# Re-staggered start of the triangular-inverse pipeline, with later slots for the last value convolution and the value/key transposes

A Trainium2 kernel in raw Bass, reviewed for correctness before it was run.

## The reference

~~~python
import math
import jax, jax.numpy as jnp
from jax import lax
import numpy as np
D_MODEL = 1024
BATCH = 1
SEQ = 512
DEPTH = 1
MIX_WIDTH = D_MODEL
ATTN_WIDTH = D_MODEL // 2
GDN_WIDTH = MIX_WIDTH - ATTN_WIDTH
DIFF_HEAD_DIM = 128
DIFF_QK_DIM = DIFF_HEAD_DIM // 2
DIFF_HEADS = ATTN_WIDTH // DIFF_HEAD_DIM
ATTN_BLOCK = 128
GDN_HEAD_DIM = 128
GDN_HEADS = GDN_WIDTH // GDN_HEAD_DIM
CONV_WIDTH = 4
GDN_CHUNK = 64
IN_COLS = 3 * ATTN_WIDTH + 4 * GDN_WIDTH + 2 * GDN_HEADS
N_KEYS = 128
N_EXPERTS = N_KEYS * N_KEYS
PEER_HEADS = 8
PEER_TOPK = 16
PEER_KEY_DIM = 256
PEER_HALF = PEER_KEY_DIM // 2
PEER_BLOCK = 128
MOD_CHUNKS = 6
NORM_EPS = 1e-6
NEG_INF = -1e30
kernel_name = "hymba_diffattn_gdn_peer_layer"
def rms_norm(x, gain):
    xf = x.astype(jnp.float32)
    y = xf * lax.rsqrt(jnp.mean(xf * xf, axis=-1, keepdims=True) + NORM_EPS)
    return (y * gain.astype(jnp.float32)).astype(x.dtype)
def l2_norm(x):
    xf = x.astype(jnp.float32)
    return (xf * lax.rsqrt(jnp.sum(xf * xf, axis=-1, keepdims=True) + NORM_EPS)).astype(x.dtype)
def causal_depthwise_conv(x, w):
    C = x.shape[-1]
    return lax.conv_general_dilated(
        x, w[:, None, :].astype(x.dtype), window_strides=(1,),
        padding=[(CONV_WIDTH - 1, 0)], dimension_numbers=("NWC", "WIO", "NWC"),
        feature_group_count=C)
def diff_attention(q, k, v, lam):
    S = q.shape[1]
    H = DIFF_HEADS
    scale = DIFF_QK_DIM ** -0.5
    slopes = 2.0 ** (-8.0 * jnp.arange(1, H + 1, dtype=jnp.float32) / H)
    outs = []
    for blk in range(S // ATTN_BLOCK):
        q0 = blk * ATTN_BLOCK
        kv_len = q0 + ATTN_BLOCK
        qb = q[:, q0:kv_len]
        kb = k[:, :kv_len]
        vb = v[:, :kv_len]
        s = jnp.einsum("bqhmd,bkhmd->bhmqk", qb, kb).astype(jnp.float32) * scale
        rel = (q0 + jnp.arange(ATTN_BLOCK))[:, None] - jnp.arange(kv_len)[None, :]
        bias = jnp.where(rel >= 0, -slopes[:, None, None] * rel, NEG_INF)
        p = jax.nn.softmax(s + bias[None, :, None], axis=-1)
        pd = p[:, :, 0] - lam * p[:, :, 1]
        outs.append(jnp.einsum("bhqk,bkhd->bqhd", pd.astype(v.dtype), vb))
    return jnp.concatenate(outs, axis=1)
def gated_delta_rule_chunked(q, k, v, g, beta):
    out_dtype = v.dtype
    q, k, v, g, beta = (t.astype(jnp.float32) for t in (q, k, v, g, beta))
    B, H, S, dk = k.shape
    dv = v.shape[-1]
    C = GDN_CHUNK
    N = S // C
    q = q * (dk ** -0.5)
    def chunks(t):
        return t.reshape(B, H, N, C, *t.shape[3:])
    q, k, v, g, beta = (chunks(t) for t in (q, k, v, g, beta))
    g = jnp.cumsum(g, axis=-1)
    k_beta = k * beta[..., None]
    v_beta = v * beta[..., None]
    incl = jnp.tril(jnp.ones((C, C), dtype=bool))
    strict = jnp.tril(jnp.ones((C, C), dtype=bool), k=-1)
    gdiff = g[..., :, None] - g[..., None, :]
    decay = jnp.where(incl, jnp.exp(jnp.where(incl, gdiff, 0.0)), 0.0)
    L = jnp.where(strict, jnp.einsum("bhnid,bhnjd->bhnij", k_beta, k) * decay, 0.0)
    rhs = jnp.concatenate([v_beta, k_beta * jnp.exp(g)[..., None]], axis=-1)
    sol = lax.linalg.triangular_solve(L, rhs, left_side=True, lower=True, unit_diagonal=True)
    u, w = sol[..., :dv], sol[..., dv:]
    qk = jnp.einsum("bhnid,bhnjd->bhnij", q, k) * decay
    g_last = g[..., -1]
    def step(state, xs):
        q_c, k_c, u_c, w_c, g_c, gl_c, qk_c = xs
        v_new = u_c - jnp.einsum("bhik,bhkv->bhiv", w_c, state)
        o = (jnp.einsum("bhik,bhkv->bhiv", q_c * jnp.exp(g_c)[..., None], state)
             + jnp.einsum("bhij,bhjv->bhiv", qk_c, v_new))
        k_dec = k_c * jnp.exp(gl_c[..., None] - g_c)[..., None]
        state = state * jnp.exp(gl_c)[..., None, None] + jnp.einsum("bhik,bhiv->bhkv", k_dec, v_new)
        return state, o
    xs = tuple(jnp.moveaxis(t, 2, 0) for t in (q, k, u, w, g, g_last, qk))
    state0 = jnp.zeros((B, H, dk, dv), jnp.float32)
    _, o = lax.scan(step, state0, xs)
    o = jnp.moveaxis(o, 0, 2).reshape(B, H, S, dv)
    return o.astype(out_dtype)
def hybrid_mixer(h, w_in, conv_w, a_log, dt_bias, lambda_q1, lambda_k1, lambda_q2, lambda_k2,
                 attn_norm_gain, gdn_norm_gain, w_out, lambda_init):
    B, S, _ = h.shape
    A, G = ATTN_WIDTH, GDN_WIDTH
    proj = h @ w_in
    qa = proj[..., 0:A].reshape(B, S, DIFF_HEADS, 2, DIFF_QK_DIM)
    ka = proj[..., A:2 * A].reshape(B, S, DIFF_HEADS, 2, DIFF_QK_DIM)
    va = proj[..., 2 * A:3 * A].reshape(B, S, DIFF_HEADS, DIFF_HEAD_DIM)
    lam = (jnp.exp(jnp.sum(lambda_q1.astype(jnp.float32) * lambda_k1.astype(jnp.float32)))
           - jnp.exp(jnp.sum(lambda_q2.astype(jnp.float32) * lambda_k2.astype(jnp.float32)))
           + lambda_init)
    oa = diff_attention(qa, ka, va, lam)
    oa = rms_norm(oa, attn_norm_gain) * (1.0 - lambda_init)
    qkv = jax.nn.silu(causal_depthwise_conv(proj[..., 3 * A:3 * A + 3 * G], conv_w))
    qg = l2_norm(qkv[..., 0:G].reshape(B, S, GDN_HEADS, GDN_HEAD_DIM))
    kg = l2_norm(qkv[..., G:2 * G].reshape(B, S, GDN_HEADS, GDN_HEAD_DIM))
    vg = qkv[..., 2 * G:3 * G].reshape(B, S, GDN_HEADS, GDN_HEAD_DIM)
    z = proj[..., 3 * A + 3 * G:3 * A + 4 * G].reshape(B, S, GDN_HEADS, GDN_HEAD_DIM)
    b_lin = proj[..., 3 * A + 4 * G:3 * A + 4 * G + GDN_HEADS].astype(jnp.float32)
    a_lin = proj[..., 3 * A + 4 * G + GDN_HEADS:].astype(jnp.float32)
    beta = jax.nn.sigmoid(b_lin)
    g = -jnp.exp(a_log.astype(jnp.float32)) * jax.nn.softplus(a_lin + dt_bias.astype(jnp.float32))
    og = gated_delta_rule_chunked(
        qg.transpose(0, 2, 1, 3), kg.transpose(0, 2, 1, 3), vg.transpose(0, 2, 1, 3),
        g.transpose(0, 2, 1), beta.transpose(0, 2, 1))
    og = og.transpose(0, 2, 1, 3)
    og = rms_norm(og, gdn_norm_gain) * jax.nn.silu(z)
    y = jnp.concatenate([oa.reshape(B, S, A), og.reshape(B, S, G)], axis=-1)
    return y @ w_out
def peer_ffn(h, w_query, sub_keys, expert_down, expert_up):
    B, S, D = h.shape
    P = PEER_BLOCK
    K = PEER_TOPK
    blocks = h.reshape((B * S) // P, P, D)
    def block_fn(xb):
        q = (xb @ w_query).reshape(P, PEER_HEADS, 2, PEER_HALF)
        s = jnp.einsum("phcd,hcnd->phcn", q, sub_keys)
        s_top, i_top = lax.top_k(s, K)
        cand = s_top[:, :, 0, :, None] + s_top[:, :, 1, None, :]
        cand_idx = i_top[:, :, 0, :, None] * N_KEYS + i_top[:, :, 1, None, :]
        best, pos = lax.top_k(cand.reshape(P, PEER_HEADS, K * K), K)
        idx = jnp.take_along_axis(cand_idx.reshape(P, PEER_HEADS, K * K), pos, axis=-1)
        gates = jax.nn.softmax(best.astype(jnp.float32), axis=-1).astype(xb.dtype)
        idx = idx.reshape(P, PEER_HEADS * K)
        u = expert_down[idx]
        act = jax.nn.gelu(jnp.einsum("pd,ped->pe", xb, u), approximate=False)
        coef = gates.reshape(P, PEER_HEADS * K) * act
        return jnp.einsum("pe,ped->pd", coef, expert_up[idx])
    return lax.map(block_fn, blocks).reshape(B, S, D)
def setup_inputs(seed: int = 0) -> dict:
    key = jax.random.key(seed)
    ks = jax.random.split(key, 24)
    D = D_MODEL
    def nrm(k, shape, scale):
        return jax.random.normal(k, shape, jnp.float32) * scale
    dt = jnp.exp(jax.random.uniform(ks[10], (DEPTH, GDN_HEADS), jnp.float32,
                                    minval=math.log(1e-3), maxval=math.log(1e-1)))
    return {
        "x": nrm(ks[0], (BATCH, SEQ, D), 1.0),
        "c": nrm(ks[1], (BATCH, D), 1.0),
        "w_mod": nrm(ks[2], (DEPTH, D, MOD_CHUNKS * D), 0.5 * D ** -0.5),
        "b_mod": nrm(ks[3], (DEPTH, MOD_CHUNKS * D), 0.01),
        "pre_mix_gain": 1.0 + nrm(ks[4], (DEPTH, D), 0.02),
        "post_mix_gain": 1.0 + nrm(ks[5], (DEPTH, D), 0.02),
        "pre_ffn_gain": 1.0 + nrm(ks[6], (DEPTH, D), 0.02),
        "post_ffn_gain": 1.0 + nrm(ks[7], (DEPTH, D), 0.02),
        "w_in": nrm(ks[8], (DEPTH, D, IN_COLS), D ** -0.5),
        "conv_w": nrm(ks[9], (DEPTH, CONV_WIDTH, 3 * GDN_WIDTH), CONV_WIDTH ** -0.5),
        "a_log": jnp.log(jax.random.uniform(ks[11], (DEPTH, GDN_HEADS), jnp.float32,
                                             minval=1.0, maxval=16.0)),
        "dt_bias": dt + jnp.log(-jnp.expm1(-dt)),
        "lambda_q1": nrm(ks[12], (DEPTH, DIFF_QK_DIM), 0.1),
        "lambda_k1": nrm(ks[13], (DEPTH, DIFF_QK_DIM), 0.1),
        "lambda_q2": nrm(ks[14], (DEPTH, DIFF_QK_DIM), 0.1),
        "lambda_k2": nrm(ks[15], (DEPTH, DIFF_QK_DIM), 0.1),
        "attn_norm_gain": 1.0 + nrm(ks[16], (DEPTH, DIFF_HEAD_DIM), 0.02),
        "gdn_norm_gain": 1.0 + nrm(ks[17], (DEPTH, GDN_HEAD_DIM), 0.02),
        "w_out": nrm(ks[18], (DEPTH, MIX_WIDTH, D), MIX_WIDTH ** -0.5),
        "w_query": nrm(ks[19], (DEPTH, D, PEER_HEADS * PEER_KEY_DIM), D ** -0.5),
        "sub_keys": nrm(ks[20], (DEPTH, PEER_HEADS, 2, N_KEYS, PEER_HALF), PEER_HALF ** -0.5),
        "expert_down": nrm(ks[21], (DEPTH, N_EXPERTS, D), D ** -0.5),
        "expert_up": nrm(ks[22], (DEPTH, N_EXPERTS, D), D ** -0.5),
    }
def reference(x, c, w_mod, b_mod, pre_mix_gain, post_mix_gain, pre_ffn_gain, post_ffn_gain,
              w_in, conv_w, a_log, dt_bias, lambda_q1, lambda_k1, lambda_q2, lambda_k2,
              attn_norm_gain, gdn_norm_gain, w_out, w_query, sub_keys, expert_down, expert_up):
    for layer in range(DEPTH):
        mod = jax.nn.silu(c) @ w_mod[layer] + b_mod[layer]
        shift_m, scale_m, gate_m, shift_f, scale_f, gate_f = (
            m[:, None, :] for m in jnp.split(mod, MOD_CHUNKS, axis=-1))
        lambda_init = 0.8 - 0.6 * math.exp(-0.3 * layer)
        h = rms_norm(x, pre_mix_gain[layer]) * (1.0 + scale_m) + shift_m
        y = hybrid_mixer(h, w_in[layer], conv_w[layer], a_log[layer], dt_bias[layer],
                         lambda_q1[layer], lambda_k1[layer], lambda_q2[layer], lambda_k2[layer],
                         attn_norm_gain[layer], gdn_norm_gain[layer], w_out[layer], lambda_init)
        x = x + gate_m * rms_norm(y, post_mix_gain[layer])
        h = rms_norm(x, pre_ffn_gain[layer]) * (1.0 + scale_f) + shift_f
        y = peer_ffn(h, w_query[layer], sub_keys[layer], expert_down[layer], expert_up[layer])
        x = x + gate_f * rms_norm(y, post_ffn_gain[layer])
    return x
_drawn_inputs = setup_inputs
def setup_inputs(seed=0):
    import zlib
    import numpy as np
    out = dict(_drawn_inputs(seed))
    spreads = {}
    factors = {'post_ffn_gain': 8.0, 'lambda_q2': 4.591, 'gdn_norm_gain': 3.018}
    for name, (base, spread) in spreads.items():
        noise = np.random.default_rng([zlib.crc32(name.encode()), seed]).standard_normal(out[name].shape)
        drawn = base * np.exp(spread * noise) if base else spread * noise
        out[name] = __import__('jax').numpy.asarray(drawn.astype(out[name].dtype))
    for name, factor in factors.items():
        out[name] = (out[name] * factor).astype(out[name].dtype)
    return out
~~~

## The kernel before

This version passed the check below.

Parts that the change does not touch are left out, as marked.

~~~python
import math
from contextlib import ExitStack
import concourse.bass as bass
from concourse import mybir
F32 = mybir.dt.float32
F32R = mybir.dt.float32r
BF16 = mybir.dt.bfloat16
I32 = mybir.dt.int32
U32 = mybir.dt.uint32
ALU = mybir.AluOpType
ACT = mybir.ActivationFunctionType
AX_X = mybir.AxisListType.X
P = 128
D = 1024
SEQ = 512
KD = D // P
NB = SEQ // P
H = 4
HD = 128
QK = 64
CH = 128
NCH = SEQ // CH
CJ = 64
EPS = 1e-6
NEG = -1e30
LOG_FLOOR = -1e4
LOWEST = -3.4e38
LAMBDA_INIT = 0.8 - 0.6 * math.exp(0.0)
PH = 8
TOPK = 16
N_TILES = 128
T_VA, T_Z, T_KQ, T_GDN, T_OUT, T_QUERY = 0, 4, 8, 16, 28, 36
SLOT0 = T_KQ + 2
N_MOD = 48
T_DOWN = 52
T_UP = T_DOWN + N_TILES
T_ALL = T_UP + N_TILES
RAW = 4
SPLIT = 2
AHEAD = RAW + 2
WSLOT = 4
BEST = (3, 25, 57, 89)
NG = NB - 1
TD = NG * P
ROWS = 8
PICKS = PH * TOPK
APICK = 8
MGROUP = 16
DOWN_BANK = (6, 7, 4, 5)
GATE_TILE = 116
GATE_BANK = (4, 0)
ASQ_STEPS = (1, 4, 7, 8)
CELLS = N_TILES * P * TD
SGROUP = 8
FIRST_PACED, LAST_PACED = 7, 124
POOL_DOWN = 9
LAST = 2
EARLY = 32
GDN_ORDER = (4, 5, 6, 7, 0, 1, 2, 3, 8, 9, 10, 11)
WARM = 11
WARM_QUERY = 6
FINISH = (3, 0, 1, 2)
# ... lines 63 to 65 left out
def build(nc, x, c, mod_tiles, mod_bias_col, gain_cols, in_tiles,
          ba_w, conv_col, a_log, dt_bias, lambdas, head_gain_cols, out_tiles, query_tiles, keys_t,
          expert_tiles, out):
    act_dram = nc.dram_tensor("act_scratch", (N_TILES, P, SEQ), F32).ap()
    gate_flat = nc.dram_tensor("gate_scratch", (CELLS + NG * P * PICKS,), F32).ap()
    gate_dram = gate_flat[0:CELLS].rearrange("(n p t) -> n p t", n=N_TILES, p=P)
    x1_dram = nc.dram_tensor("x1_scratch", (NB, P, D), F32).ap()
    with ExitStack() as ctx:
        def sem(name):
            return ctx.enter_context(nc.semaphore(name))
# ... lines 76 to 123 left out
        TT = at("TT", [P, NB, 512], F32)
        PM = at("PM", [P, NB, 512], F32)
# ... lines 126 to 131 left out
        negm = at("negm", [P, 512], F32)
        wk = at("wk", [P, 4, 512], F32, t_base + 2 * 512 * 4)
        vbeta = at("vbeta", [P, NB, 512], F32, after_t)
        c_row = at("c_row", [P, D], F32, after_t + D * 4)
        masks = at("masks", [P, 10, P], F32)
        state = at("state", [P, 512], F32)
        vnew = at("vnew", [P, 512], F32)
        ones = at("ones", [P, P], F32, cursor[0] - 512 * 4)
        mrow = at("mrow", [P, 576], F32, cursor[0] + 3 * P * 4)
        gsm = at("gsm", [P, 288], F32)
        baw = at("baw", [P, KD, 8], F32)
        modcol = at("modcol", [P, 6, KD], F32)
        gcol = at("gcol", [P, 2, KD], F32)
        baT = at("baT", [8, SEQ], F32, kq + 2 * H * SEQ * 4 - SEQ * 4)
        baw_hi = at("baw_hi", [P, KD, 8], F32R, after_t + 2048)
        baw_lo = at("baw_lo", [P, KD, 8], F32R)
        xij = at("xij", [P, 2, P], I32, after_t)
        whi_x = at("whi_x", [P, 2, D // 2], F32R, k_at - 4 * SEQ * 4)
        wlo_x = at("wlo_x", [P, 2, D // 2], F32R)
        whi_y = at("whi_y", [P, 2, D // 2], F32R, k_at + 4 * SEQ * 4)
        wlo_y = at("wlo_y", [P, 2, D // 2], F32R)
        LT = at("LT", [P, NB, 512], F32, acts)
        LM = at("LM", [P, NB, 512], F32)
        QKT = at("QKT", [P, NB, 512], F32)
        wT = at("wT", [P, NB, 512], F32)
        egT = at("egT", [P, NB, 512], F32, cursor[0] - NB * 512 * 4)
        carried = vbeta[:, 0, :]
        E = vbeta
        v_copy = {10: state, 11: vnew}
        def out_weights(n):
            if n % 4 >= 2:
                return ((whi_x, wlo_x), (whi_y, wlo_y))[n % 4 - 2]
            return (whi[:, n % SPLIT, :].rearrange("p (a n) -> p a n", a=2),
                    wlo[:, n % SPLIT, :].rearrange("p (a n) -> p a n", a=2))
        def o_hi(k):
            return act_hi[:, k, :] if k < 4 else act_lo[:, k - 4, :]
        def o_lo(k):
            return act_hi[:, k + 4, :] if k < 4 else act_lo[:, k, :]
        M_NOT_AFTER, M_NOT_U, M_U, M_FIRST, MT = 0, 1, 2, 3, 4
        def mask4(m):
            return masks[:, m, :].unsqueeze(1).to_broadcast([P, H, P])
        def by_head(ap):
            return ap.rearrange("p (h n) -> p h n", h=H)
        conv_w = mrow[:, 0:48].rearrange("p (n j) -> p n j", n=12)
        hgain = mrow[:, 48:50]
        lam_in = mrow[:, 304:560]
        lam = mrow[:, 560:564]
        eps_t = small[:, 0:1]
        ssq = small[:, 4:8]
        rstd = small[:, 8:12]
        ssq2 = small[:, 32:40]
        asm = small[:, 40:52].rearrange("p (s v) -> p s v", s=2)
        rx = small[:, 56:60]
        G_BETA, G_Y, G_AY, G_SP, G_LNB, G_A, G_DEC, G_BEXP, G_LOG = range(9)
        G_C, G_B = G_Y, G_AY
        QK_STEPS = (6, 7, 8, 9)
        VK_STEPS = (10, 12, 14, 16)
        V_STEPS = (6, 7, 8, 9)
        CONV_STEPS = {10: (3, 4, 5), 11: (6, 7, 8)}
        CROW_STEPS = (1, 4, 5)
        CEXP_STEPS = (2, 3, 5, 6)
        SUMS_AT = 10
        ROW_BANK = (3, 4, 5, 2)
        GRAM_BANK = (6, 0, 3, 4)
        T1_BANK = (5, 2, 3, 4)
        def g16(i):
            return gsm[:, 16 * i:16 * i + 16]
        g_last = gsm[:, 144:160]
        sums = gsm[:, 216:264]
        cum, cum_last, k_sums, q_sums = (gsm[:, 216 + 16 * i:232 + 16 * i] for i in range(4))
        o_ms = gsm[:, 176:208]
        def heads(g0):
            return o_ms.rearrange("p (b g) -> p b g", b=NB)[:, :, g0:g0 + 4]
        alog4 = gsm[:, 208:212]
        dt4 = gsm[:, 212:216]
        bank = [ctx.enter_context(nc.psum_tensor(f"bank{i}", [P, 512], F32)) for i in range(8)]
        cursor[0] = phase
        S = at("S", [P, NB, 2 * PH, P], F32)
        keys = at("keys", [P, 2 * PH, P], F32)
        qTs = at("qTs", [P, 2, SEQ], F32)
        hfl2 = at("hfl2", [P, 4, SEQ], F32)
        modf = at("modf", [P, 8, D], F32, phase + 32 * 1024)
        zeros = at("zeros", [P, NB * SEQ], F32, kq)
        cursor[0] = phase + 64 * 1024
        whi4 = at("whi4", [P, WSLOT, D], F32R)
        wlo4 = at("wlo4", [P, WSLOT, D], F32R)
        late = cursor[0]
        aout = at("aout", [P, 2, SEQ], F32)
        cand = at("cand", [P, PH, 256], F32)
        match = at("match", [P, PH, TOPK, TOPK], BF16)
        topf = at("topf", [P, 2 * PH, TOPK], BF16)
        best = at("best", [P, PH, TOPK], F32)
        pos = at("pos", [P, P], U32)
        posi = at("posi", [P, P], U32)
        posf = at("posf", [P, P], BF16)
        pick = at("pick", [P, 3, P], F32)
        gsum = at("gsum", [P, 2 * PH], F32)
        esp = at("esp", [P, P], F32)
        first_u = at("first_u", [P, P], U32)
        first_f = at("first_f", [P, P], F32)
        cell = at("cell", [P, P], F32)
        spare = at("spare", [P, P], F32)
        idx_cell = at("idx_cell", [P, NG, P], U32)
        merged = at("merged", [P, NG, P], F32)
        top = at("top", [P, NB, 2 * PH, TOPK], F32)
        topi = at("topi", [P, NB, 2 * PH, TOPK], U32)
        assert cursor[0] <= 228704
        cursor[0] = phase
        a_in = at("a_in", [P, RAW, TD], F32)
        g_in = at("g_in", [P, RAW, TD], F32)
        coef = at("coef", [P, WSLOT, TD], F32)
        chi = at("chi", [P, WSLOT, TD], F32R)
        clo = at("clo", [P, WSLOT, TD], F32R)
        idx_row = at("idx_row", [P, P], U32)
        idx_act = at("idx_act", [P, P], U32)
# ... lines 247 to 258 left out
        s_lo = sem("split_lo_ready")
        s_used = sem("split_used")
        s_x = [sem(f"x_landed{b}") for b in range(NB)]
        s_crow = sem("c_landed")
# ... lines 263 to 397 left out
        def _(sp):
# ... lines 399 to 451 left out
            for n in range(AHEAD):
                load_raw(T_DOWN + n, expert_tiles[n])
            def down_tiles(t0, count):
                with sp.Fori(0, count // 4) as i:
                    for j in range(4):
                        t = i * 4 + (t0 + j)
                        sp.wait_ge(s_act, t + 1)
                        dq(act_dram[t], aout[:, j % 2, :]).then_inc(s_ast[j % 2], 16)
# ... lines 460 to 508 left out
        def _(pool):
# ... lines 510 to 526 left out
            def lo(n, j):
                pool.wait_ge(s_hi, n + 1)
                g.tensor_tensor(wlo[:, j % SPLIT, :], raw[:, j % RAW, :],
                                whi[:, j % SPLIT, :].bitcast(F32), ALU.subtract).then_inc(s_lo, 1)
            def lows(t0, t1):
                with pool.Fori(0, (t1 - t0) // RAW) as i:
                    for j in range(RAW):
                        lo(i * RAW + (t0 + j), t0 + j)
            def by_head(ap):
                return ap.rearrange("p (h n) -> p h n", h=H)
# ... lines 537 to 614 left out
        def _(act):
            sc = nc.scalar
            def hi(n):
# ... lines 618 to 622 left out
                if T_QUERY + 2 <= n < T_QUERY + 4:
                    act.wait_ge(s_used, T_QUERY)
                elif n >= SPLIT:
                    act.wait_ge(s_used, n - SPLIT + 1)
                sc.copy(whi[:, n % SPLIT, :], raw[:, n % RAW, :]).then_inc(s_hi, 1)
            act.wait_ge(s_pool, 1)
# ... lines 629 to 693 left out
            hi(T_KQ)
            act.wait_ge(s_used, T_KQ - 1)
            for b in range(NB):
                sc.copy(va[:, b, :], bank[b][:]).then_inc(s_nat, 1)
            hi(T_KQ + 1)
            act.wait_ge(s_used, T_KQ)
            for b in range(NB):
                sc.activation(zs[:, b, :], bank[4 + b][:], ACT.Silu).then_inc(s_nat, 1)
            def kq_copy(n):
                act.wait_ge(s_used, n + 1)
                h = (n - T_KQ) // 2
                dst, scale = (qaT, QK ** -0.5) if (n - T_KQ) % 2 else (kaT, 1.0)
# ... lines 706 to 733 left out
            for s in range(T_OUT - SLOT0):
# ... lines 735 to 738 left out
                if s == H * NB:
                    act.wait_ge(s_used, T_OUT - 1)
                    sc.copy(v_copy[10][:], bank[T_OUT % 2][:]).then_inc(s_vc, 1)
                    act.wait_ge(s_oa, SUMS_AT + 1)
# ... lines 743 to 750 left out
                    g = (s - 10) // 4
                    c0 = GDN_ORDER[4 * g]
                    act.wait_ge(s_conv, 4 * g + 4)
                    sc.activation(qkvT[:, c0:c0 + 4, :], qkvT[:, c0:c0 + 4, :],
                                  ACT.Silu).then_inc(s_silu, 1)
                    if g == 0:
                        act.wait_ge(s_modu, 40)
                if s in (11, 14):
                    g = (s - 11) // 3
                    c0 = GDN_ORDER[4 * g]
                    act.wait_ge(s_silu, g + 1)
                    for n in range(c0, c0 + 4):
                        sc.activation(l2r[:, n, :], qkvT[:, n, :], ACT.Square).then_inc(s_sq, 1)
            act.wait_ge(s_gcol2, 1)
            sc.activation(g16(G_BEXP), g16(G_B), ACT.Exp)
            sc.activation(g16(G_DEC), g16(G_DEC), ACT.Exp)
            sc.activation(g_last, cum_last, ACT.Exp)
            for t in range(NB):
                act.wait_ge(s_du[0], t + 1)
                sc.activation(E[:, t, :], E[:, t, :], ACT.Exp).then_inc(s_de, 1)
            act.wait_ge(s_used, T_OUT)
            sc.copy(v_copy[11][:], bank[(T_OUT - 1) % 2][:]).then_inc(s_vc, 1)
            def first_t(t):
                act.wait_ge(s_t1, t + 1)
                sc.copy(Tm[:, t, :], bank[T1_BANK[t]][:]).then_inc(s_td, 1)
            def last_tap(m):
                act.wait_ge(s_vc, m - 9)
                c = GDN_ORDER[m]
                sc.mul(qkvT[:, c, :], v_copy[m][:], conv_w[:, c, 3:4]).then_inc(s_vtap, 1)
            first_t(0)
            first_t(1)
            last_tap(10)
            def c_exps(t):
                act.wait_ge(s_du[1], t + 1)
                sc.activation(QKT[:, t, :], QKT[:, t, :], ACT.Exp)
                sc.activation(egT[:, t, :], bank[7 - t % 2][:], ACT.Exp).then_inc(s_ce, 1)
            def silu_v(h):
                act.wait_ge(s_conv, 9 + h)
                last = sc.activation(qkvT[:, 8 + h, :], qkvT[:, 8 + h, :], ACT.Silu)
                if h == H - 1:
                    last.then_inc(s_silu, 1)
            def head_squares(b, g0, junk):
                for g in range(g0, g0 + H):
                    last = sc.activation(junk[:, b, (g % H) * HD:(g % H + 1) * HD],
                                         onat[:, b, g * HD:(g + 1) * HD], ACT.Square,
                                         accum_out=o_ms[:, 8 * b + g:8 * b + g + 1])
                return last
            for n in range(6 * NB):
                t = n % NB
                act.wait_ge(s_pp, n + 1)
                if n >= NB:
                    act.wait_ge(s_tt, n - NB + 1)
                if n < 5 * NB:
                    sc.copy(PM[:, t, :], bank[t % 2][:]).then_inc(s_pc, 1)
                else:
                    sc.copy(PM[CJ:P, t, 0:H * CJ], bank[t % 2][CJ:P, 0:H * CJ]).then_inc(s_pc, 1)
                if n < 2:
                    first_t(n + 2)
                if n == 4:
                    last_tap(11)
                if n in CEXP_STEPS:
                    c_exps(CEXP_STEPS.index(n))
                if n == VK_STEPS[0]:
                    hi(T_OUT + 1)
                if n in V_STEPS:
                    silu_v(V_STEPS.index(n))
                if n in ASQ_STEPS:
                    b = ASQ_STEPS.index(n)
                    act.wait_ge(s_oa, H * NB)
                    last = head_squares(b, 0, vbeta)
                    if b == NB - 1:
                        last.then_inc(s_asq, 1)
                if n == VK_STEPS[0] + 2:
                    act.wait_ge(s_ams, 1)
                    sc.activation(heads(0), heads(0), ACT.Sqrt).then_inc(s_asq, 1)
                if 2 <= n < 5 * NB + 2:
                    m = n - 2
                    act.wait_ge(s_tr, m + 1)
                    sc.copy(TT[:, m % NB, :], bank[4 + m % 2][:]).then_inc(s_tc, 1)
            for t in range(NB):
                act.wait_ge(s_uw, t + 1)
                if t == 0:
                    act.wait_ge(s_qg, 1)
                sc.copy(u[:, t, :], bank[2 * (t % 2)][:])
                sc.copy(wT[:, t, :], bank[2 * (t % 2) + 1][:]).then_inc(s_uwc, 1)
            def gate_copy(g):
                act.wait_ge(s_gsp, g + 1)
                for half in range(2):
                    last = sc.copy((gate_m, gate_f)[g][:, half * 512:(half + 1) * 512],
                                   bank[GATE_BANK[g] + half][:])
                last.then_inc(s_gate, 1)
            def o_rounded(k):
                act.wait_ge(s_oT, k + 1)
                sc.activation(o_hi(k), bank[6 + k % 2][:], ACT.Identity,
                              scale=hgain[:, k // 4:k // 4 + 1]).then_inc(s_ohi, 1)
            o_rounded(0)
            o_rounded(1)
            gate_copy(0)
            for c in range(NCH):
                act.wait_ge(s_qkv, c + 1)
                sc.copy(onat[:, c, 512:1024], bank[2 + c % 2][:]).then_inc(s_oc, 1)
                if c < 2:
                    o_rounded(2 + c)
                act.wait_ge(s_oc, c + 1)
                head_squares(c, H, TT).then_inc(s_osq, 1)
                for n in (c - 1, c) if c == NCH - 1 else (c - 1,):
                    if n >= 0:
                        act.wait_ge(s_oms, n + 1)
                        rows = o_ms[:, 8 * n + 4:8 * n + 8]
                        sc.activation(rows, rows, ACT.Sqrt).then_inc(s_omr, 1)
            def out_hi(n):
                raw_wait(act, n)
                if n >= T_OUT + 4:
                    act.wait_ge(s_used, n - 3)
                sc.copy(out_weights(n)[0][:], raw[:, n % RAW, :].rearrange("p (a n) -> p a n", a=2)
                        ).then_inc(s_hi, 1)
# ... lines 867 to 888 left out
            for b in range(NB):
                if b < NB - 1:
                    act.wait_ge(s_yb, b + 1)
                else:
                    act.wait_ge(s_used, T_QUERY)
                y_square(b, 1).then_inc(s_yq, 1)
                if b >= 1:
# ... lines 896 to 911 left out
            for n in range(16):
                act.wait_ge(s_used, T_QUERY + n + 1)
                if n >= 2:
                    act.wait_ge(s_qs, n - 1)
# ... lines 916 to 922 left out
            scores_copied(15)
            def hi_of_down(i, j, t0):
                n = T_DOWN + 3 + t0 + j
                act.wait_ge(s_raw[n % RAW], i * 16 + 16 * (n // RAW + 1))
                sc.copy(whi4[:, n % WSLOT, :], raw[:, n % RAW, :]).then_inc(s_hi, 1)
            def gelu_of(i, j, t0, guarded=True):
                act.wait_ge(s_used, i * 4 + (T_DOWN + t0 + j + 1))
                if guarded:
                    act.wait_ge(s_ast[j % 2], i * 32 + 16 * ((t0 + j) // 2))
                sc.activation(aout[:, j % 2, :], bank[DOWN_BANK[j]][:], ACT.Gelu).then_inc(s_act, 1)
            def down_tiles(t0, count):
                with act.Fori(0, count // 4) as i:
                    for j in range(4):
                        hi_of_down(i, j, t0)
                        gelu_of(i, j, t0)
            def picked_exp(b):
                act.wait_ge(s_best, b + 1)
# ... lines 940 to 963 left out
            def up_ahead(t, i, j, more):
                if more:
                    act.wait_ge(s_used, t + T_UP)
                    round_coef(t + 3, j + 3)
                    n = T_UP + 3 + j
# ... lines 969 to 991 left out
        def _(pe):
# ... lines 993 to 995 left out
            def column_tile(slot, out_bank, h_low=None, whi=whi, wlo=wlo, between=None):
                for k in range(KD):
# ... lines 998 to 1004 left out
                    last = mm(out_bank[:], wlo[:, slot, w], act_hi[:, k, :], start=False,
                              stop=(k == KD - 1))
                last.then_inc(s_used, 1)
            def natural_tile(slot, q, banks):
                for b in range(NB):
                    for kk in range(2):
# ... lines 1011 to 1015 left out
                        last = mm(banks[b][:], act_lo[:, k, a], whi[:, slot, w], start=False,
                                  stop=(k == KD - 1))
                last.then_inc(s_used, 1)
            pe.wait_ge(s_pool, 1)
            pe.wait_ge(s_crow, 16)
# ... lines 1021 to 1033 left out
            def natural_by_block(q):
                for kk in range(2):
# ... lines 1036 to 1038 left out
                    for b in range(NB):
# ... lines 1040 to 1042 left out
                        last = mm(bank[b][:], act_lo[:, k, a], whi[:, 0, w], start=False, stop=False)
                last.then_inc(s_used, 1)
            for n in range(T_KQ):
                split_wait(n)
# ... lines 1047 to 1117 left out
            def rows_of(column, t, to):
# ... lines 1119 to 1121 left out
                last.then_inc(s_row, 1)
            def grams(t0):
                for t in (t0, t0 + 1):
                    if t == 1:
                        pe.wait_ge(s_vc, 1)
# ... lines 1127 to 1132 left out
            for s in range(T_OUT - SLOT0):
# ... lines 1134 to 1158 left out
                if 2 <= s <= H * NB:
                    values(s - 2)
            def first_transposes(t):
                pe.wait_ge(s_t0, t + 1)
                for h in range(H):
                    last = nc.tensor.transpose(bank[T1_BANK[t]][:, hs(h)], TT[:, t, hs(h)], ident[:])
                last.then_inc(s_t1, 1)
            def c_rows(t):
# ... lines 1167 to 1171 left out
                rows_of(G_C, t, bank[7 - t % 2])
            first_transposes(0)
            first_transposes(1)
            c_rows(0)
            def qk_products(t):
# ... lines 1177 to 1198 left out
                    if n == 1:
                        pe.wait_ge(s_vc, 2)
                else:
                    pe.wait_ge(s_tm, n - NB + 1)
                if n >= 2:
                    pe.wait_ge(s_pc, n - 1)
                for h in range(H):
                    last = mm(bank[t % 2][:, hs(h)], LM[:, t, hs(h)], Tm[:, t, hs(h)], start=True, stop=True)
                last.then_inc(s_pp, 1)
            def level_t(n):
                k, t = divmod(n, NB)
                pe.wait_ge(s_pc, n + 1)
                if n < NB:
                    pe.wait_ge(s_td, min(n + 2, NB))
                else:
                    pe.wait_ge(s_tc, n - NB + 1)
                if n >= 2:
                    pe.wait_ge(s_tm, n - 1)
                for h in range(H):
                    last = mm(bank[2 + t % 2][:, hs(h)], TT[:, t, hs(h)], PM[:, t, hs(h)],
                              start=True, stop=True)
                last.then_inc(s_tt, 1)
            def t_transposes(n):
                t = n % NB
                pe.wait_ge(s_tm, n + 1)
                if n == 0:
                    pe.wait_ge(s_td, NB)
                if n >= 2:
                    pe.wait_ge(s_tc, n - 1)
                for h in range(H):
                    last = nc.tensor.transpose(bank[4 + t % 2][:, hs(h)], Tm[:, t, hs(h)], ident[:])
                last.then_inc(s_tr, 1)
            def join_p(t):
                n = 5 * NB + t
                pe.wait_ge(s_tm, 4 * NB + t + 1)
                pe.wait_ge(s_pc, n - 1)
                for h in range(H):
                    last = mm(bank[t % 2][CJ:P, h * CJ:(h + 1) * CJ], LT[:, t, h * HD + CJ:(h + 1) * HD],
                              Tm[:, t, h * HD:h * HD + CJ], start=True, stop=True)
                last.then_inc(s_pp, 1)
            def join_t(t):
                pe.wait_ge(s_pc, 5 * NB + t + 1)
                pe.wait_ge(s_tc, 4 * NB + t + 1)
                if t < 2:
                    pe.wait_ge(s_tm, 5 * NB + t - 1)
                else:
                    pe.wait_ge(s_td, NB + t - 1)
                for h in range(H):
                    last = mm(bank[2 + t % 2][0:CJ, h * CJ:(h + 1) * CJ], PM[CJ:P, t, h * CJ:(h + 1) * CJ],
                              TT[CJ:P, t, h * HD + CJ:(h + 1) * HD], start=True, stop=True)
                last.then_inc(s_tt, 1)
            for n in range(6 * NB + 1):
                if n < 5 * NB:
                    level_p(n)
                elif n < 6 * NB:
                    join_p(n - 5 * NB)
                if n < 2:
                    first_transposes(n + 2)
                if 1 <= n <= 5 * NB:
                    level_t(n - 1)
                elif n > 5 * NB:
                    join_t(n - 5 * NB - 1)
                if 2 <= n < 5 * NB + 2:
                    t_transposes(n - 2)
                if n in CROW_STEPS:
                    c_rows(CROW_STEPS.index(n) + 1)
                if n in QK_STEPS:
                    qk_products(QK_STEPS.index(n))
                if n in VK_STEPS:
                    vk_transposes(VK_STEPS.index(n))
            for t in range(NB):
                pe.wait_ge(s_td, NB + t + 1)
                if t == 0:
                    pe.wait_ge(s_td, 2 * NB)
                    pe.wait_ge(s_vtd, 2 * NB)
                if t >= 2:
                    pe.wait_ge(s_uwc, t - 1)
                for h in range(H):
                    mm(bank[2 * (t % 2)][:, hs(h)], TT[:, t, hs(h)], vbeta[:, t, hs(h)], start=True, stop=True)
                for h in range(H):
                    last = mm(bank[2 * (t % 2) + 1][:, hs(h)], kbeg[:, t, hs(h)], TT[:, t, hs(h)],
                              start=True, stop=True)
                last.then_inc(s_uw, 1)
            def gate_row(g):
                for k in range(KD):
                    last = mm(bank[GATE_BANK[g] + k // 4][:, blk(k % 4)],
                              gcol[:, g, k:k + 1].to_broadcast([P, P]), ident[:], start=True, stop=True)
                last.then_inc(s_gsp, 1)
            def head_transposes(k):
                if k == 0:
                    pe.wait_ge(s_ona, NB)
                if k == 4:
                    pe.wait_ge(s_on, NB)
                if k >= 2:
                    pe.wait_ge(s_olo, k - 1)
                for b in range(NB):
                    last = nc.tensor.transpose(bank[6 + k % 2][:, blk(b)], onat[:, b, blk(k)], ident[:])
                last.then_inc(s_oT, 1)
            head_transposes(0)
            head_transposes(1)
            pe.wait_ge(s_gcol, 1)
            pe.wait_ge(s_tc, 5 * NB)
            gate_row(0)
            pe.wait_ge(s_uwc, NB)
            for c in range(NCH):
                pe.wait_ge(s_st, c + 1)
                for h in range(H):
                    last = mm(bank[0][:, hs(h)], wT[:, c, hs(h)], state[:, hs(h)], start=True, stop=True)
                last.then_inc(s_wS, 1)
                if c == 0:
                    pe.wait_ge(s_qg, 1)
                if c >= 2:
                    pe.wait_ge(s_oc, c - 1)
                for h in range(H):
                    mm(bank[2 + c % 2][:, hs(h)], qkvT[:, h, blk(c)], state[:, hs(h)], start=(h == 0),
                       stop=False, skip_group_check=True)
                pe.wait_ge(s_vn, c + 1)
                if c < NCH - 1:
                    for h in range(H):
# ... lines 1318 to 1326 left out
            def out_tile(n):
# ... lines 1328 to 1330 left out
                for b in range(NB):
                    if n == T_OUT and b == 2:
                        pe.wait_ge(s_oc, NCH)
                    for kk in range(2):
# ... lines 1335 to 1337 left out
                        last = mm(bank[b][:], o_lo(k)[:, blk(b)], h[:, kk, :], start=False, stop=(k == KD - 1))
                last.then_inc(s_used, 1)
            for n in range(T_OUT, T_OUT + 2):
                out_tile(n)
# ... lines 1342 to 1345 left out
            for b in range(NB):
                for q in range(4):
# ... lines 1348 to 1357 left out
                    if b == NB - 1:
                        last.then_inc(s_used, 1)
                if b < NB - 1:
                    last.then_inc(s_yb, 1)
# ... lines 1362 to 1385 left out
            def query_part(n, k):
# ... lines 1387 to 1390 left out
                if k == KD - 1:
                    last.then_inc(s_used, 1)
            split_wait(T_QUERY + 1)
            for k in range(KD):
# ... lines 1395 to 1436 left out
            def up_tile(t, j, start):
                pe.wait_ge(s_lo, t + (T_UP + 1))
                pe.wait_ge(s_clo, t + 1)
                for b in range(NG):
                    if start and b == 2:
                        pe.wait_ge(s_act, N_TILES)
                    for half in range(2):
                        last = up_half(j, b, half, start, False)
                last.then_inc(s_used, 1)
            for t in range(4):
                up_tile(t, t, t == 0)
# ... lines 1448 to 1461 left out
        def _(dve):
# ... lines 1463 to 1567 left out
            def conv(n):
                dve.wait_ge(s_used, T_GDN + n + 1)
                for j in (3, 2, 1, 0):
                    last = conv_part(n, bank[n % 2][:], j)
# ... lines 1572 to 1643 left out
                stt(out=g16(G_B), in0=k_sums, scalar=-0.5, in1=g16(G_B), op0=ALU.mult, op1=ALU.add)
                tt(g16(G_DEC), cum_last, g16(G_A), ALU.subtract).then_inc(s_gcol2, 1)
            def q_column():
                dve.wait_ge(s_l2r, 2)
                stt(out=g16(G_C), in0=q_sums, scalar=-0.5, in1=cum, op0=ALU.mult, op1=ALU.add)
                v.drain()
                ts(g16(G_C), g16(G_C), math.log(HD ** -0.5), None, ALU.add).then_inc(s_gcol2, 1)
            def decay_args(out, t, row_bank, mask):
                for h in range(H):
                    w = slice(h * HD, (h + 1) * HD)
                    last = stt(out=out[:, t, w], in0=bank[row_bank][:, w],
                               scalar=g16(G_A)[:, 4 * t + h:4 * t + h + 1], in1=masks[:, mask, :],
                               op0=ALU.subtract, op1=ALU.add)
                return last
            v.drain()
            for s in range(T_OUT - SLOT0):
                if 3 <= s <= H * NB + 1:
                    attn_out(s - 3)
                if s < H * NB:
                    biased(s)
                if s == H * NB:
                    k_columns()
                for m in range(EARLY + 2 * s, min(EARLY + 2 * s + 2, 40)):
                    mod_tile(m)
                if EARLY + 2 * s == 38:
                    mod_columns(1, 0, KD)
                if T_GDN <= SLOT0 + s < T_OUT - 2:
                    conv(SLOT0 + s - T_GDN)
                if s < H * NB:
                    difference(s)
            for t in range(NB):
                dve.wait_ge(s_row, t + 1)
                decay_args(E, t, ROW_BANK[t], M_NOT_AFTER).then_inc(s_du[0], 1)
            attn_out(H * NB - 1)
            q_column()
            def level_factors(t):
                dve.wait_ge(s_kg, t + 1)
                dve.wait_ge(s_de, t + 1)
                tt(LT[:, t, :], E[:, t, :], bank[GRAM_BANK[t]][:], ALU.mult)
            def first_level(t):
                tt(by_head(TT[:, t, :]), by_head(LT[:, t, :]), mask4(M_FIRST), ALU.mult)
            def first_inverse(t):
                tt(by_head(TT[:, t, :]), ident[:].unsqueeze(1).to_broadcast([P, H, P]),
                   by_head(TT[:, t, :]), ALU.subtract).then_inc(s_t0, 1)
            def c_args(t):
                dve.wait_ge(s_row, NB + t + 1)
                decay_args(QKT, t, 7 - t % 2, M_NOT_U).then_inc(s_du[1], 1)
            def decayed_qk(t):
                dve.wait_ge(s_ce, t + 1)
                dve.wait_ge(s_kg, NB + t + 1)
                tt(QKT[:, t, :], QKT[:, t, :], bank[7 - t % 2][:], ALU.mult).then_inc(s_vtd, 1)
            def masked(n):
                k, t = divmod(n, NB)
                if k >= 1:
                    dve.wait_ge(s_pp, n - NB + 1)
                tt(by_head(LM[:, t, :]), by_head(LT[:, t, :]), mask4(MT + 1 + k), ALU.mult).then_inc(s_lm, 1)
            for t0 in (0, 2):
                pair = (t0, t0 + 1)
                for t in pair:
                    level_factors(t)
                v.drain()
                for t in pair:
                    first_level(t)
                v.drain()
                for t in pair:
                    first_inverse(t)
                if t0 == 0:
                    dve.wait_ge(s_used, T_OUT)
                for t in pair:
                    masked(t)
            c_args(0)
            def scaled_vk(t):
                dve.wait_ge(s_vt, t + 1)
                tt(by_head(vbeta[:, t, :]), by_head(bank[6][:]), bc(g16(G_BETA), t), ALU.mult)
                tt(by_head(kbeg[:, t, :]), by_head(bank[7][:]), bc(g16(G_BEXP), t), ALU.mult)
                tt(by_head(kdec[:, t, :]), by_head(bank[7][:]), bc(g16(G_DEC), t),
                   ALU.mult).then_inc(s_vtd, 1)
            def updated(n):
                k, t = divmod(n, NB)
                dve.wait_ge(s_tt, n + 1)
                tt(Tm[:, t, :], Tm[:, t, :], bank[2 + t % 2][:], ALU.subtract).then_inc(s_tm, 1)
            def joined(t):
                dve.wait_ge(s_tt, 5 * NB + t + 1)
                ts(by_head(TT[0:CJ, t, :])[:, :, CJ:HD],
                   bank[2 + t % 2][0:CJ, 0:H * CJ].rearrange("p (h n) -> p h n", h=H), -1.0, None,
                   ALU.mult).then_inc(s_td, 1)
            for n in range(5 * NB):
                updated(n)
                if n + 1 in CROW_STEPS:
                    c_args(CROW_STEPS.index(n + 1) + 1)
                for m, steps in CONV_STEPS.items():
                    if n in steps:
                        if n == steps[0]:
                            dve.wait_ge(s_vtap, m - 9)
                        last = conv_part(m, v_copy[m][:], 2 - steps.index(n))
                        if n == steps[-1]:
                            last.then_inc(s_conv, 1)
                if n == CONV_STEPS[11][-1]:
                    v.drain()
                    v.memset(state[:], 0.0).then_inc(s_st, 1)
                if n in QK_STEPS:
                    decayed_qk(QK_STEPS.index(n))
                if n in VK_STEPS:
                    if n == VK_STEPS[0]:
                        dve.wait_ge(s_asq, 1)
                        ts(heads(0), heads(0), 1.0 / HD, EPS, ALU.mult, ALU.add).then_inc(s_ams, 1)
                    scaled_vk(VK_STEPS.index(n))
                if n == VK_STEPS[3]:
                    dve.wait_ge(s_asq, 2)
                    v.reciprocal(heads(0), heads(0))
                if n + NB < 5 * NB:
                    v.drain()
                    masked(n + NB)
            for t in range(NB):
                joined(t)
            for b in range(NB):
                o = by_head(onat[:, b, 0:512])
                tt(o, o, o_ms[:, 8 * b:8 * b + 4].unsqueeze(2).to_broadcast([P, H, P]),
                   ALU.mult).then_inc(s_ona, 1)
            def mean_squares(t):
                dve.wait_ge(s_osq, t + 1)
                rows = o_ms[:, 8 * t + 4:8 * t + 8]
                ts(rows, rows, 1.0 / HD, EPS, ALU.mult, ALU.add).then_inc(s_oms, 1)
            def gated_heads(t):
                dve.wait_ge(s_osq, t + 1)
                o = onat[:, t, 512:1024]
# ... lines 1770 to 2075 left out
def kernel(**inputs):
# ... lines 2077 to 2090 left out
    A = 512
# ... lines 2092 to 2119 left out
    for name, v in arrays.items():
        v = np.ascontiguousarray(v)
        feed[f"in_{name}"] = v
        args.append(nc.dram_tensor(f"in_{name}", v.shape, mb.dt.from_np(v.dtype), kind="ExternalInput").ap())
    out = nc.dram_tensor("out", (NB, P, D), mb.dt.from_np(np.dtype("float32")), kind="ExternalOutput").ap()
# ... lines 2125 to 2128 left out
~~~

## The change

The change lets the inverse for chunks 0 and 1 start on TensorE while VectorE is still preparing chunks 2 and 3. VectorE therefore interleaves the first masks with the later chunks' factors, and the transposes and copies of chunks 2 and 3 move behind the first level products. To relieve the early steps, the convolution of the last value tile, its Silu and the four value/key transposes move to later steps of the same 20-step loop. The arithmetic is meant to stay the same.

~~~diff
--- before.py
+++ after.py
@@ -184,11 +184,11 @@
         rx = small[:, 56:60]
         G_BETA, G_Y, G_AY, G_SP, G_LNB, G_A, G_DEC, G_BEXP, G_LOG = range(9)
         G_C, G_B = G_Y, G_AY
         QK_STEPS = (6, 7, 8, 9)
-        VK_STEPS = (10, 12, 14, 16)
-        V_STEPS = (6, 7, 8, 9)
-        CONV_STEPS = {10: (3, 4, 5), 11: (6, 7, 8)}
+        VK_STEPS = (13, 15, 17, 19)
+        V_STEPS = (6, 7, 8, 12)
+        CONV_STEPS = {10: (3, 4, 5), 11: (9, 10, 11)}
         CROW_STEPS = (1, 4, 5)
         CEXP_STEPS = (2, 3, 5, 6)
         SUMS_AT = 10
         ROW_BANK = (3, 4, 5, 2)
@@ -803,11 +803,12 @@
                 if n < 5 * NB:
                     sc.copy(PM[:, t, :], bank[t % 2][:]).then_inc(s_pc, 1)
                 else:
                     sc.copy(PM[CJ:P, t, 0:H * CJ], bank[t % 2][CJ:P, 0:H * CJ]).then_inc(s_pc, 1)
-                if n < 2:
-                    first_t(n + 2)
-                if n == 4:
+                if n == 1:
+                    first_t(2)
+                    first_t(3)
+                if n == 6:
                     last_tap(11)
                 if n in CEXP_STEPS:
                     c_exps(CEXP_STEPS.index(n))
                 if n == VK_STEPS[0]:
@@ -1251,14 +1252,15 @@
                 if n < 5 * NB:
                     level_p(n)
                 elif n < 6 * NB:
                     join_p(n - 5 * NB)
-                if n < 2:
-                    first_transposes(n + 2)
                 if 1 <= n <= 5 * NB:
                     level_t(n - 1)
                 elif n > 5 * NB:
                     join_t(n - 5 * NB - 1)
+                if n == 1:
+                    first_transposes(2)
+                    first_transposes(3)
                 if 2 <= n < 5 * NB + 2:
                     t_transposes(n - 2)
                 if n in CROW_STEPS:
                     c_rows(CROW_STEPS.index(n) + 1)
@@ -1696,22 +1698,31 @@
                 k, t = divmod(n, NB)
                 if k >= 1:
                     dve.wait_ge(s_pp, n - NB + 1)
                 tt(by_head(LM[:, t, :]), by_head(LT[:, t, :]), mask4(MT + 1 + k), ALU.mult).then_inc(s_lm, 1)
-            for t0 in (0, 2):
-                pair = (t0, t0 + 1)
-                for t in pair:
-                    level_factors(t)
-                v.drain()
-                for t in pair:
-                    first_level(t)
-                v.drain()
-                for t in pair:
-                    first_inverse(t)
-                if t0 == 0:
-                    dve.wait_ge(s_used, T_OUT)
-                for t in pair:
-                    masked(t)
+            for t in range(2):
+                level_factors(t)
+            v.drain()
+            for t in range(2):
+                first_level(t)
+            v.drain()
+            for t in range(2):
+                first_inverse(t)
+            level_factors(2)
+            dve.wait_ge(s_used, T_OUT)
+            masked(0)
+            v.drain()
+            first_level(2)
+            masked(1)
+            v.drain()
+            first_inverse(2)
+            level_factors(3)
+            v.drain()
+            first_level(3)
+            masked(2)
+            v.drain()
+            first_inverse(3)
+            masked(3)
             c_args(0)
             def scaled_vk(t):
                 dve.wait_ge(s_vt, t + 1)
                 tt(by_head(vbeta[:, t, :]), by_head(bank[6][:]), bc(g16(G_BETA), t), ALU.mult)
~~~

## The check

The check is the build for the chip, then a run in the instruction-level simulator with its race detector on. The run must end, and the outputs must be finite and agree with the reference within bounds. The ways it can end:

A. it passes
B. a data race: two accesses to the same memory (SBUF, PSUM or DRAM) that nothing orders, a PSUM bank conflict among them
C. a semaphore race: a wait that different increments can meet, or an increment or clear that is not ordered with a wait and can change what the wait sees
D. deadlock or hang: instructions wait on each other for ever, whether the build finds the cycle, the simulator stops, or the run times out
E. NaN or inf turns up in an output or on the way
F. wrong values: finite, but they differ from the reference by more than the check allows
G. a read of memory that was never written or still holds another tile's data, or an access out of bounds
H. the build refuses the kernel: no space, an operand or instruction that the hardware rules do not allow, or a check of the builder such as low-precision accumulation
I. the chip stops the program with an error

## The review, before the run

**Least trusted place.** `level_factors(2)` now runs before `dve.wait_ge(s_used, T_OUT)`. `LT` is placed at `acts`, and the sizes suggest `LT[:, 0:4]` covers `act_hi[:, 0:4]`, which column tile 27 still reads.
- The old code already wrote `LT[0]` and `LT[1]` ahead of that wait, ordered only by `s_kg` and the PE's program order.
- `LT[2]` needs `s_kg >= 3`, so `grams(2)`, which should follow `grams(0)` on the PE. It is safe if tile 27 is past k=2 by then.
- The call site is not shown, so a race remains possible. `LM` (`masked(0)`) and `QKT` (`c_args(0)`) still come after the wait.

**VectorE hazards in the new prologue.** The Trainium skill's VectorE page says program order alone does not make a same-engine read-after-write safe.
- `level_factors(2)` → drain → `first_level(2)` → drain → `first_inverse(2)`: covered.
- Chunk 3 has the same pattern.
- Every `masked(t)` reads an `LT[t]` that was drained earlier.

**PSUM banks.**
- Bank 3: gram 2 is read by `level_factors(2)`. `first_transposes(2)` waits for `s_t0 >= 3`, `first_t(2)` raises `s_td` to 3, and `level_t(1)` waits for 3.
- Bank 4: gram 3, then `first_transposes(3)` after `s_t0 >= 4`, then `t_transposes(0)` after `s_td >= NB`.
- Bank 2: `level_t(0)` waits for `s_td >= 2`, so `first_t(1)` has read it.
- Bank 0: `level_p(0)` follows `masked(0)`, which follows `level_factors(1)`. While `level_factors(3)` reads bank 4, the PE is not in bank 4: within its level loop it can be in banks 0–3 only.

**Start-up progress.**
- PE n=1 runs `level_p(1)`, `level_t(0)`, then transposes 2 and 3.
- `level_t(0)` needs `s_pc >= 1` and `s_td >= 2`; both precede ACT's n=1 copies.
- `masked(1)` needs no later PE work. `level_p(2)` needs `Tm[2]`, which ACT provides at n=1. No cycle.

**E against the square scratch.** ACT writes `vbeta[:,0]` at n=1 after `s_pp >= 2`, hence after `masked(1)` and the drained read of `E[0]`. Blocks 1, 2 and 3 at n=4, 7 and 8 are later than their readers.

**Last convolution.**
- `last_tap(11)` at ACT n=6 raises `s_vtap` to 2 before VectorE's n=9 wait.
- Taps at n=9, 10, 11 are separated by the drain before `masked(n + NB)`.
- `s_conv` reaches 12 at VectorE n=11. That needs `s_tt >= 12` from PE n=12, which needs `s_pc >= 12` from ACT n=11. ACT blocks for it only at n=12, after its own `s_pc` increment.
- `state` is cleared at n=11, long after convolution 10 read it; `vnew` is next written in the chunk loop.

**Value/key steps 13, 15, 17, 19.**
- All lie inside `range(5 * NB)`, so `s_vtd` still reaches 8.
- `silu_v(3)` at ACT n=12 precedes PE n=13.
- Banks 6 and 7 are released by `decayed_qk(3)` at n=9 and then by each `scaled_vk`.
- `s_asq` 1 comes at ACT n=8, `s_ams` at VectorE n=13, the square root at ACT n=15, the wait for 2 at VectorE n=19. ACT n=15 needs only VectorE n=13, which needs PE n=14: no cycle.

**Reciprocal without a drain.** It is now at n=19, where no drain follows, and later feeds the `onat` scaling.
- Four `joined` calls intervene.
- `joined(2)` waits on `join_t(2)`, which waits for `s_td >= NB + 1`, raised by `joined(0)` after the reciprocal. That closes the order.
- The old position at n=16 had no drain either and relied on the same kind of chain.

**Later weight split.** `hi(T_OUT + 1)` moves to ACT n=13. Its slot is free at `s_used >= 28`, and no visible wait up to that step depends on its low half.

**Shapes, dtypes, memory, numerics.** No buffer, operand or formula changes; only order changes.

Chances: A 86%, B 6%, C 1%, D 3%, E 0.5%, F 2%, G 0.5%, H 0.5%, I 0.5%.
Forecast: A.

## The result

The version passed the check. It also gave the right result on a Trainium2 chip.

## An earlier try

An earlier version of this change failed with a data race:

~~~text
RaceCondition: Single-core race (core 0)
READ(LT_108) without proper synchronization with prior op WRITE(LT_108) which is DVE instruction #375, but this READ is only synchronized with DVE instructions through #372.
Prior Instruction I-8005 : DVE TensorTensor wait:S[gdn_decay_exp]>=3 out=[dt.float32@LT_108_set+1024:[[2048, 128], [1, 512]]] in=[dt.float32@vbeta_89_set+1024:[[2048, 128], [1, 512]], dt.float32@bank3_set:[[512, 128], [1, 512]]] op=AluOpType.mult 
Current Instruction I-8008 : DVE TensorTensor out=[dt.float32@TT_80_set+1024:[[2048, 128], [1, 512]]] in=[dt.float32@LT_108_set+1024:[[2048, 128], [1, 512]], dt.float32@masks_91_set+384:[[1280, 128], [0, 4], [1, 128]]] op=AluOpType.mult 
~~~

From that version to this one:

~~~diff
--- before.py
+++ after.py
@@ -1704,25 +1704,28 @@
             v.drain()
             for t in range(2):
                 first_level(t)
             v.drain()
             for t in range(2):
                 first_inverse(t)
             level_factors(2)
             dve.wait_ge(s_used, T_OUT)
             masked(0)
+            v.drain()
             first_level(2)
             masked(1)
+            v.drain()
             first_inverse(2)
             level_factors(3)
             v.drain()
             first_level(3)
             masked(2)
+            v.drain()
             first_inverse(3)
             masked(3)
             c_args(0)
             def scaled_vk(t):
                 dve.wait_ge(s_vt, t + 1)
                 tt(by_head(vbeta[:, t, :]), by_head(bank[6][:]), bc(g16(G_BETA), t), ALU.mult)
                 tt(by_head(kbeg[:, t, :]), by_head(bank[7][:]), bc(g16(G_BEXP), t), ALU.mult)
                 tt(by_head(kdec[:, t, :]), by_head(bank[7][:]), bc(g16(G_DEC), t),
                    ALU.mult).then_inc(s_vtd, 1)
~~~

## Which parts matter

Each of these was run through the same check:

- the change without its part at lines 188 to 190 (from `VK_STEPS = (10, 12, 14, 16)`) of the kernel before: passed the check
- the change without its part at lines 807 to 809 (from `if n < 2:`) of the kernel before: passed the check
- the change without its part at lines 1700 to 1713 (from `for t0 in (0, 2):`) of the kernel before: passed the check

## Why

**Same-engine chains in the VectorE prologue.** These decide the result. For chunks 2 and 3, `level_factors(t)` writes `LT[:, t]`, `first_level(t)` reads it and writes `TT[:, t]`, and `first_inverse(t)` reads and rewrites that.

The earlier try had the same interleaving but lacked three `v.drain()` lines, and the race detector stopped it. The message can be placed from its offsets.
- `LT_108_set+1024` is 2·512 elements, so chunk 2.
- `bank3` is `GRAM_BANK[2]`, and `>=3` is `s_de, t + 1` for t = 2. The writer is therefore `level_factors(2)`.
- `masks_91_set+384` is 3·128, `M_FIRST`. The reader is `first_level(2)`.

Only the `s_used` wait and `masked(0)` stood between the two. The wait concerns the PE's `s_used`, and `masked(0)` is unrelated VectorE work, so neither says that #375 has finished. The detector saw order only through #372. The drain after `masked(0)` closes this.

The other two added drains cover `TT[:, 2]` between `first_level(2)` and `first_inverse(2)`, and `TT[:, 3]` in the same way. Without them those pairs have the same shape as the reported one. No run removes one drain alone, so that each is needed is a reading of the code.

**PE and ACT order at the start.** PE at n = 1 runs `level_p(1)`, `level_t(0)`, then the transposes of chunks 2 and 3. `level_t(0)` needs `s_pc >= 1` and `s_td >= 2`, which ACT supplies before its own n = 1 copies. `level_t(1)` overwrites bank 3 only after `s_td >= 3`, so after `first_t(2)` has read it.

Reverting only ACT's part, which also puts `last_tap(11)` back at n = 4, passed. `first_t(2)` then stands at ACT n = 0, after that trip's `s_pc` increment. PE has what it needs to reach the transposes, so ACT is released.

**Moved step constants.** `CONV_STEPS[11]`, `V_STEPS` and `VK_STEPS` must agree. VectorE finishes convolution 11 at n = 11, which raises `s_conv` to 12. `updated(11)` there needs `s_tt >= 12`, so PE's `level_t(11)`, so `s_pc >= 12`, which ACT raises at n = 11. ACT's `silu_v(3)` waits for `s_conv >= 12` only at n = 12.

Had `V_STEPS` kept its last entry 9, ACT would wait there after raising `s_pc` to 10. VectorE could not pass n = 10, whose `s_tt >= 11` needs `s_pc >= 11` from ACT's n = 10. That is a deadlock (not run).

The taps at n = 9, 10 and 11 are each followed by the drain before `masked(n + NB)`, which runs for n up to 15.

The last `VK_STEPS` entry, 19, is the last trip of VectorE's `range(5 * NB)`. With 20, VectorE would never run `scaled_vk(3)`. `s_vtd` would stop at 7 and the PE's later wait for `2 * NB` would never end (not run).

Reverting the three constants together passed, so the rest does not depend on their new values.

**LT over the activations.** `level_factors(2)` writes `LT` before the wait for `s_used` at `T_OUT`. The detector found no race there. The order presumably comes from `s_kg` and PE program order, but most lines of `grams` and the place of its calls are left out above.

**What is not settled.** Removing the PE part alone was not run. Neither was any mix of old and new step constants.

## On a chip

This version also gave the right result on a Trainium2 chip, so nothing is left open for this one result. Whether the earlier try would have gone wrong there is not run: the Trainium skill's VectorE page reports stale same-engine reads on silicon between two consecutive operations, and says that one intervening VectorE operation removed them in the measured cases. `masked(0)` stood between the pair the detector refused, so that refusal does not by itself show a wrong value on a chip.

## The review in hindsight

The forecast was right. The deciding step was the line "`level_factors(2)` → drain → `first_level(2)` → drain → `first_inverse(2)`: covered", with the same check for chunk 3. The earlier try failed on the first link of exactly that chain, and its repair adds drains on these links.

The counts for `s_conv`, `s_pc` and `s_tt` around n = 11 and 12 were also what separates this version from a hang, and they hold.

One weakness is the ranking. "Least trusted place" went to `LT` over `act_hi`, which the run found clean. The interleaved VectorE chain was the more fragile spot: the old code separated each stage with a drain for a whole pair, and the new order had to place the drains for chunks 2 and 3 again by hand. The review closed this correctly but did not say that `masked(0)` in between would not have been enough for the check.

## What to carry to other kernels

When work on one engine is interleaved to hide latency, follow each buffer from its writer to its reader again and find the drain or semaphore between them. The race detector here did not accept an unrelated instruction in between, nor a wait on another engine's progress that did not itself depend on the write.

When steps of a software pipeline move, check the producer's step, the consumer's step and their semaphore targets together. Check that each waiter has already raised what its producer needs, and that the last step still lies inside the loop that runs it.
